# Batched matrix product minus a tensor, with fp16 operands

A Trainium2 kernel in Tile, and a series of changes to it. Each change is traced through the code, then its result is given.

SP moves 64 row tiles through `x_ring` (16 slots) and `so_ring` (32 slots); `so_ring` stages the weights, holds `sub_value` and then holds the output. ScalarE casts each tile of `x` to fp16, and PE, or VectorE for the pairs in `ON_DVE`, transposes it as fp32 words that each carry two fp16 values. PE then runs sixteen matmuls per tile into one of three PSUM slots, and VectorE subtracts `sub_value` from the sum, writing in place in `so_ring`. All of this is hand-ordered inside `tc.tile_critical`: nine `counter` semaphores order the engines, and transfers increment `lane` semaphores, which are handed out again only when every earlier tag on them is in `known`. At the end SP waits for the lanes that are not yet known to have landed.

## The reference

~~~python
import numpy as np
def setup_inputs():
    batch, m, k, n = 16, 512, 1024, 768
    return {
        "x": np.random.randn(batch, m, k).astype(np.float32),
        "weight": np.random.randn(k, n).astype(np.float32),
        "sub_value": np.random.randn(batch, m, n).astype(np.float32),
    }
def reference(x: np.ndarray, weight: np.ndarray, sub_value: np.ndarray) -> np.ndarray:
    return (np.matmul(x, weight) - sub_value).astype(np.float32)
import numpy as _np_drawn
_drawn = setup_inputs
def setup_inputs():
    _np_drawn.random.seed(147538502)
    return _drawn()
~~~

## The kernel

This version passes the check below.

~~~python
from contextlib import ExitStack
import concourse.bass as bass
import concourse.tile as tile
from concourse import bass_utils, mybir
from concourse._compat import with_exitstack
from concourse.masks import make_identity
P = 128
Q = 32
F32 = mybir.dt.float32
F16 = mybir.dt.float16
S = 8
NX, NSO = 16, 32
N16, NXT, NPT, NPO = 4, 5, 2, 3
N16P, NXTP = 2, 2
TA = 2
CA = 2
LEAD_DVE = 7
PER = 4
HEAD = 3
ON_DVE = frozenset(range(18, 60, 6))
LOOP = None
TRANSFERS = [
    ('x', 0, 1), ('w', 0, 1), ('x', 1, 1), ('w', 1, 1), ('x', 2, 1), ('w', 2, 1),
    ('w', 3, 1), ('x', 3, 2), ('s', 0, 1), ('x', 5, 3), ('s', 1, 3), ('x', 8, 3),
    ('s', 4, 4), ('x', 11, 5), ('s', 8, 8), ('x', 16, 8), ('x', 24, 3), ('s', 16, 8),
    ('x', 27, 5), ('o', 0, 8), ('s', 24, 8), ('x', 32, 8), ('s', 32, 8), ('o', 8, 8),
    ('x', 40, 8), ('s', 40, 8), ('x', 48, 8), ('o', 16, 8), ('o', 24, 8), ('s', 48, 8),
    ('x', 56, 8), ('s', 56, 8), ('o', 32, 8), ('o', 40, 8), ('o', 48, 8), ('o', 56, 4),
    ('o', 60, 2), ('o', 62, 1), ('o', 63, 1),
]
class Queue:
    def __init__(self, nc, engine):
        self.nc, self.engine, self.ops, self.seen = nc, engine, [], {}
    def add(self, make, waits=(), then=None, always=False):
        need = []
        for sem, value in waits:
            if value > 0 and (always or self.seen.get(sem.name, 0) < value):
                self.seen[sem.name] = value
                need.append((sem, value))
        self.ops.append((make, need, then))
    def emit(self, ops, value=lambda sem, v: v, after=lambda sem: None):
        for make, need, then in ops:
            for sem, v in need[:-1]:
                self.engine.wait_ge(sem, value(sem, v))
                after(sem)
            ins = make()
            if need:
                sem, v = need[-1]
                ins.wait_op(sem, value(sem, v), "sem-ge")
                after(sem)
            if then:
                ins.then_inc(*then)
    def emit_loop(self, bodies):
        first, second = bodies[0], bodies[1]
        sems, firsts, steps = {}, {}, {}
        for one in bodies:
            assert [[s.name for s, _ in n] for _, n, _ in one] == [[s.name for s, _ in n] for _, n, _ in first]
        for make, need, then in first:
            for sem, v in need:
                sems[sem.name] = sem
                firsts.setdefault(sem.name, []).append(v)
        later = {}
        for make, need, then in second:
            for sem, v in need:
                later.setdefault(sem.name, []).append(v)
        grow = {s: later[s][0] - firsts[s][0] for s in firsts}
        for n, one in enumerate(bodies):
            at = {s: iter(v) for s, v in firsts.items()}
            for _, need, _ in one:
                for sem, v in need:
                    assert v == next(at[sem.name]) + n * grow[sem.name]
        for s, v in firsts.items():
            steps[s] = [b - a for a, b in zip(v, v[1:] + [v[0] + grow[s]])]
        regs = {s: self.engine.alloc_register(f"at_{s}") for s in sems}
        for s, r in regs.items():
            self.engine.reg_mov(r, firsts[s][0])
        left = {s: iter(v) for s, v in steps.items()}
        def after(sem):
            step = next(left[sem.name])
            if step:
                self.engine.reg_add(regs[sem.name], regs[sem.name], step)
        with self.engine.Fori(0, len(bodies)):
            self.emit(first, value=lambda sem, v: regs[sem.name], after=after)
@with_exitstack
def kernel_body(
    ctx: ExitStack,
    tc: tile.TileContext,
    x: bass.AP,
    weight: bass.AP,
    sub_value: bass.AP,
    out: bass.AP,
):
    nc = tc.nc
    x_flat = x.flatten_outer_dims()
    sub_flat = sub_value.flatten_outer_dims()
    out_flat = out.flatten_outer_dims()
    M_TOT, K = x_flat.shape
    _, N = weight.shape
    n_mt = M_TOT // P
    NS = N // 2
    KW = K // 2
    n_c = KW // P
    x_s = x_flat.rearrange("(s p j) k -> s p j k", p=P, j=S)
    sub_s = sub_flat.rearrange("(s p j) n -> s p j n", p=P, j=S)
    out_s = out_flat.rearrange("(s p j) n -> s p j n", p=P, j=S)
    w_c = weight.rearrange("(c p r) n -> c p r n", p=P, r=2)
    section = ctx.enter_context(ExitStack())
    section.enter_context(tc.tile_critical(no_gpsimd_drain=True))
    def sbuf(name, shape, dtype):
        return ctx.enter_context(nc.sbuf_tensor(name, shape, dtype)).ap()
    def psum(name, shape, dtype):
        return ctx.enter_context(nc.psum_tensor(name, shape, dtype)).ap()
    ident = sbuf("ident", [P, P], F32)
    w_sb = sbuf("w_sb", [P, n_c, 2, N], F16)
    x_ring = sbuf("x_ring", [P, NX, K], F32)
    so_ring = sbuf("so_ring", [P, NSO, N], F32)
    x16_b = sbuf("x16_b", [P, N16, K], F16)
    xt_b = sbuf("xt_b", [P, NXT, K], F16)
    x16p_b = sbuf("x16p_b", [P, N16P, 2, K], F16)
    xtp_b = sbuf("xtp_b", [P, NXTP, 2, K], F16)
    idle_w = sbuf("idle_w", [P, P], F16)
    idle_x = sbuf("idle_x", [P, 512], F16)
    pt_b = psum("pt_b", [P, NPT, K], F16)
    po_b = psum("po_b", [P, NPO, 2, 512], F32)
    counter = {}
    for name in ("ident", "idle", "w", "cast", "evac", "pair", "turn", "mul", "finish"):
        counter[name] = tc.alloc_semaphore(name)
    so_far = dict.fromkeys(counter, 0)
    def count(name):
        so_far[name] += 1
        return (counter[name], 1)
    sp, pe = Queue(nc, nc.sync), Queue(nc, nc.tensor)
    act, dve, pool = Queue(nc, nc.scalar), Queue(nc, nc.vector), Queue(nc, nc.gpsimd)
    pool.add(lambda: nc.gpsimd.memset(ident, 0.0), then=count("ident"))
    pool.add(lambda: nc.gpsimd.affine_select(
        out=ident, in_=ident, compare_op=mybir.AluOpType.not_equal, fill=1.0, base=0,
        pattern=[[-1, P]], channel_multiplier=1,
    ), waits=[(counter["ident"], 1)], then=count("ident"))
    ready = (counter["pair"], counter["evac"])
    def loaded_matmul(out, weights, moving, start, stop):
        with nc.discard():
            full = nc.tensor.matmul(out, weights, moving, start=start, stop=stop).ins
        return nc.tensor.add_instruction(mybir.InstMatmult(
            name=nc.get_next_instruction_name(), engine=full.engine, ins=list(full.ins), outs=list(full.outs),
            start_tensor_calc=full.start_tensor_calc, stop_tensor_calc=full.stop_tensor_calc,
            tile_size=full.tile_size, tile_position=full.tile_position, ldweights=False,
        ))
    landed = {}
    cast_at, evac_at, pair_at, turn_at, mul_at, finish_at, w_at = {}, {}, {}, {}, {}, {}, {}
    slot = {}
    used = dict.fromkeys(("x16", "xt", "x16p", "xtp", "pt", "po"), 0)
    holder = {}
    def take(pool_name, n, mi):
        b = used[pool_name] % n
        used[pool_name] += 1
        slot[pool_name, mi] = b
        before = holder.get((pool_name, b))
        holder[pool_name, b] = mi
        return b, before
    todo = list(TRANSFERS)
    done = {"w": set(), "x": set(), "s": set(), "o": set(), "cast": set(), "finish": set()}
    staged = {}
    lanes = []
    of_x, of_s, of_o = {}, {}, {}
    known = set()
    def lane(tag):
        for one in lanes:
            if one["tags"] <= known:
                break
        else:
            one = {"sem": tc.alloc_semaphore(f"lane{len(lanes)}"), "value": 0, "tags": set()}
            lanes.append(one)
        one["value"] += 16
        one["tags"].add(tag)
        return one["sem"], one["value"]
    def issue():
        nonlocal known
        while todo:
            kind, at, n = todo[0]
            span = set(range(at, at + n))
            old = {t - NX if kind == "x" else t - NSO for t in span}
            need, by = {
                "w": (set(), "o"),
                "x": ({t for t in old if t >= 0}, "cast"),
                "s": ({t for t in old if t >= 0}, "o"),
                "o": (span, "finish"),
            }[kind]
            if not need <= done[by]:
                return
            todo.pop(0)
            done[kind] |= span
            if kind == "w":
                first = NSO - 2 * (n_c - at)
                st = so_ring[:, first : first + 2]
                sem, value = lane((kind, at))
                sp.add(lambda st=st, at=at: nc.sync.dma_start(out=st, in_=w_c[at]), then=(sem, 16))
                for r in range(2):
                    dve.add(
                        lambda at=at, r=r, st=st: nc.vector.tensor_copy(out=w_sb[:, at, r], in_=st[:, r]),
                        waits=[(sem, value)], then=count("w"),
                    )
                    staged[first + r] = so_far["w"]
                w_at[at] = so_far["w"]
                continue
            ring, size, view = {
                "x": (x_ring, NX, x_s), "s": (so_ring, NSO, sub_s), "o": (so_ring, NSO, out_s)
            }[kind]
            here = ring[:, at % size : at % size + n]
            there = view[at // S][:, at % S : at % S + n]
            waits = []
            if kind == "x" and need:
                waits.append((counter["cast"], max(cast_at[t] for t in need)))
                last = max(need, key=lambda t: cast_at[t])
                known |= {tag for t, tag in of_x.items() if t in cast_at and cast_at[t] <= cast_at[last]}
            if kind == "s":
                for t in need:
                    waits.append(landed["o", t])
                    known.add(of_o[t])
                for t in span:
                    if t % NSO in staged:
                        waits.append((counter["w"], staged.pop(t % NSO)))
                        known |= {("w", c) for c in w_at if w_at[c] <= waits[-1][1]}
            if kind == "o":
                waits.append((counter["finish"], max(finish_at[t] for t in need)))
                known |= {of_s[t] for t in finish_at if finish_at[t] <= max(finish_at[u] for u in need)}
            sem, value = lane((kind, at))
            for t in span:
                landed[kind, t] = (sem, value)
                {"x": of_x, "s": of_s, "o": of_o}[kind][t] = (kind, at)
            if kind == "o":
                here, there = there, here
            sp.add(lambda here=here, there=there: nc.sync.dma_start(out=here, in_=there), waits, (sem, 16))
    def cast(mi):
        assert mi in done["x"]
        done["cast"].add(mi)
        x_in = x_ring[:, mi % NX]
        first = mi - mi % 2
        waits = [landed["x", mi]]
        if first in ON_DVE:
            if mi == first:
                b, before = take("x16p", N16P, mi)
                if before is not None:
                    waits.append((counter["pair"], pair_at[before]))
            to = x16p_b[:, slot["x16p", first], mi - first]
        else:
            b, before = take("x16", N16, mi)
            if before is not None:
                waits.append((counter["turn"], turn_at[before]))
            to = x16_b[:, b]
        act.add(lambda: nc.scalar.copy(out=to, in_=x_in), waits, count("cast"))
        cast_at[mi] = so_far["cast"]
        issue()
    def transposes(mi):
        def one(c):
            def f():
                waits = []
                if c == 0:
                    b, before = take("pt", NPT, mi)
                    waits.append((counter["cast"], cast_at[mi]))
                    if before is not None:
                        waits.append((counter["evac"], evac_at[before]))
                b = slot["pt", mi]
                words = pt_b[:, b].bitcast(F32)[:, c * P : (c + 1) * P]
                from_ = x16_b[:, slot["x16", mi]].bitcast(F32)[:, c * P : (c + 1) * P]
                last = c == n_c - 1
                pe.add(lambda: nc.tensor.transpose(words, from_, ident), waits, count("turn") if last else None)
                if last:
                    turn_at[mi] = so_far["turn"]
                    d, before = take("xt", NXT, mi)
                    waits = [(counter["turn"], turn_at[mi])]
                    if before is not None:
                        waits.append((counter["mul"], mul_at[before]))
                    act.add(lambda: nc.scalar.copy(out=xt_b[:, d], in_=pt_b[:, b]), waits, count("evac"))
                    evac_at[mi] = so_far["evac"]
            return f
        return [one(c) for c in range(n_c)]
    def transposes_dve(mi):
        x16 = x16p_b[:, slot["x16p", mi]].bitcast(F32).rearrange("p j (c q) -> p (j c) q", c=n_c)
        blocks = [(a, b) for a in range(P // Q) for b in range(P // Q)]
        def one(n, a, b):
            def f():
                waits = []
                if n == 0:
                    d, before = take("xtp", NXTP, mi)
                    waits.append((counter["cast"], cast_at[mi + 1]))
                    if before is not None:
                        waits.append((counter["mul"], mul_at[before + 1]))
                xt = xtp_b[:, slot["xtp", mi]].bitcast(F32).rearrange("p j (c m) -> p (j c) m", c=n_c)
                last = n == len(blocks) - 1
                dve.add(lambda: nc.vector.transpose(
                    xt[b * Q : (b + 1) * Q, :, a * Q : (a + 1) * Q],
                    x16[a * Q : (a + 1) * Q, :, b * Q : (b + 1) * Q],
                ), waits, count("pair") if last else None)
                if last:
                    pair_at[mi] = so_far["pair"]
            return f
        return [one(n, a, b) for n, (a, b) in enumerate(blocks)]
    def matmuls(mi, c):
        first = mi - mi % 2
        on_dve = first in ON_DVE
        waits = []
        if c == 0:
            b, before = take("po", NPO, mi)
            waits.append((counter["pair"], pair_at[first]) if on_dve else (counter["evac"], evac_at[mi]))
            if before is not None:
                waits.append((counter["finish"], finish_at[before]))
        if mi <= HEAD:
            waits.append((counter["w"], w_at[c]))
        xt = xtp_b[:, slot["xtp", first], mi - first] if on_dve else xt_b[:, slot["xt", mi]]
        po = po_b[:, slot["po", mi]]
        for r in range(2):
            weights = xt[:, 2 * P * c + r : 2 * P * (c + 1) : 2]
            pe.add(lambda weights=weights: nc.tensor.ldweights(weights, tile_position=(0, 0)), [w for w in waits if w[0] in ready])
            waits = [w for w in waits if w[0] not in ready]
            for h in range(2):
                last = c == n_c - 1 and r == 1 and h == 1
                pe.add(lambda r=r, h=h, weights=weights: loaded_matmul(
                    po[:, h, :NS],
                    weights,
                    w_sb[:, c, r, h * NS : (h + 1) * NS],
                    start=(c == 0 and r == 0),
                    stop=(c == n_c - 1 and r == 1),
                ), waits, count("mul") if last else None)
                waits = []
        if c == n_c - 1:
            mul_at[mi] = so_far["mul"]
    def finish(mi):
        assert mi in done["s"]
        done["finish"].add(mi)
        o = so_ring[:, mi % NSO].rearrange("p (h n) -> p h n", h=2)
        po = po_b[:, slot["po", mi]]
        dve.add(lambda: nc.vector.tensor_tensor(
            out=o, in0=po[:, :, :NS], in1=o, op=mybir.AluOpType.subtract
        ), [landed["s", mi], (counter["mul"], mul_at[mi])], count("finish"))
        finish_at[mi] = so_far["finish"]
        issue()
    issue()
    starts = len(dve.ops)
    dve.add(lambda: nc.vector.memset(idle_w, 0.0), then=count("idle"))
    dve.add(lambda: nc.vector.memset(idle_x, 0.0), then=count("idle"))
    dve.ops = dve.ops[starts:] + dve.ops[:starts]
    def idle(n):
        for _ in range(n):
            pe.add(
                lambda: nc.tensor.matmul(po_b[:, NPO - 1, 0], idle_w, idle_x, start=True, stop=True),
                [(counter["idle"], 2)],
            )
    def lead(mi):
        return LEAD_DVE if mi - mi % 2 in ON_DVE else TA + CA
    def transpose_tile(mi):
        for f in transposes(mi):
            f()
    idle(13)
    cast(0)
    pe.add(lambda: nc.tensor.matmul(po_b[:, NPO - 1, 0], idle_w, idle_x, start=True, stop=True), [(counter["ident"], 2)])
    transpose_tile(0)
    idle(5)
    matmuls(0, 0)
    cast(1)
    transpose_tile(1)
    idle(4)
    matmuls(0, 1)
    matmuls(1, 0)
    matmuls(1, 1)
    cast(2)
    transpose_tile(2)
    idle(3)
    matmuls(0, 2)
    matmuls(1, 2)
    for c in range(3):
        matmuls(2, c)
    cast(3)
    transpose_tile(3)
    for mi in range(HEAD):
        matmuls(mi, 3)
        finish(mi)
    for mi in range(HEAD + 1, HEAD + TA):
        cast(mi)
        transpose_tile(mi)
    for mi in range(HEAD + TA, n_mt):
        if mi - lead(mi) < HEAD:
            cast(mi)
    waiting = []
    marks = {}
    for mi in range(HEAD, n_mt):
        marks[mi] = len(pe.ops)
        if LOOP and mi >= LOOP[0] and (mi - LOOP[0]) % LOOP[1] == 0 and mi <= LOOP[0] + LOOP[1] * LOOP[2]:
            pe.seen.clear()
        t = mi + TA
        tr = transposes(t) if t < n_mt and t - t % 2 not in ON_DVE else []
        for c in range(n_c):
            matmuls(mi, c)
            if tr:
                tr[c]()
        for t in range(mi, n_mt):
            if t - lead(t) == mi:
                cast(t)
        finish(mi)
        if mi + LEAD_DVE - 1 in ON_DVE:
            waiting += transposes_dve(mi + LEAD_DVE - 1)
        for f in waiting[:PER]:
            f()
        del waiting[:PER]
    assert not todo
    marks[n_mt] = len(pe.ops)
    for q in (sp, act, dve, pool):
        q.emit(q.ops)
    if LOOP:
        first, size, times = LOOP
        pe.emit(pe.ops[: marks[first]])
        ends = [marks[first + size * n] for n in range(times + 1)]
        pe.emit_loop([pe.ops[a:b] for a, b in zip(ends, ends[1:])])
        pe.emit(pe.ops[ends[-1] :])
    else:
        pe.emit(pe.ops)
    left = [one for one in lanes if not one["tags"] <= known]
    last = next(one for one in left if of_o[n_mt - 1] in one["tags"])
    for one in left:
        if one is not last:
            nc.sync.wait_ge(one["sem"], one["value"])
    section.close()
    with tc.tile_critical(sync_engine=mybir.EngineType.SP, no_gpsimd_drain=True):
        nc.sync.wait_ge(last["sem"], last["value"])
_INS = ['x', 'weight', 'sub_value']
_OUTS = [((16, 512, 768), 'float32')]
def kernel(**inputs):
    import numpy as _np
    import concourse.bacc as _bacc
    import concourse.tile as _tile
    from concourse import mybir as _mybir
    from concourse.bass_utils import run_bass_kernel_spmd as _run
    nc = _bacc.Bacc("TRN2", target_bir_lowering=False, num_devices=1)
    arrays, args = {}, []
    for name in _INS:
        a = _np.ascontiguousarray(inputs[name])
        if a.dtype.kind in "iu":
            a = a.astype(_np.int64)
        arrays[f"in_{name}_dram"] = a
        args.append(nc.dram_tensor(f"in_{name}_dram", a.shape, _mybir.dt.from_np(a.dtype), kind="ExternalInput").ap())
    for i, (shape, dtype) in enumerate(_OUTS):
        dt = _mybir.dt.from_np(_np.dtype(dtype))
        args.append(nc.dram_tensor(f"out_{i}_dram", shape, dt, kind="ExternalOutput").ap())
    with _tile.TileContext(nc) as tc:
        kernel_body(tc, *args)
    r = _run(nc, [arrays], core_ids=[0])
    got = tuple(r.results[0][f"out_{i}_dram"] for i in range(len(_OUTS)))
    return got[0]
~~~

## The check

Each version is built for the chip and then run in the instruction-level simulator with its race detector on. The run must end, and the outputs must be finite and agree with the reference within bounds. A version can fail by a data race (a PSUM bank conflict among them), a semaphore race, a deadlock, NaN or inf, wrong values, a read of memory that it has not written, or a refusal by the build. The simulator fills memory that was never written with NaN and refuses most reads of bytes that still belong to an earlier tile. Tile gives a tile its slot at its first write; tiles of one tag take their slots in the order in which the code first writes them, while other ready work may be reordered; a deadlock over slots is found when the kernel is built.

## Change 1, to the kernel above

~~~diff
--- before.py
+++ after.py
@@ -104,8 +104,7 @@
     sub_s = sub_flat.rearrange("(s p j) n -> s p j n", p=P, j=S)
     out_s = out_flat.rearrange("(s p j) n -> s p j n", p=P, j=S)
     w_c = weight.rearrange("(c p r) n -> c p r n", p=P, r=2)
-    section = ctx.enter_context(ExitStack())
-    section.enter_context(tc.tile_critical(no_gpsimd_drain=True))
+    ctx.enter_context(tc.tile_critical(no_gpsimd_drain=True))
     def sbuf(name, shape, dtype):
         return ctx.enter_context(nc.sbuf_tensor(name, shape, dtype)).ap()
     def psum(name, shape, dtype):
@@ -160,21 +159,7 @@
     todo = list(TRANSFERS)
     done = {"w": set(), "x": set(), "s": set(), "o": set(), "cast": set(), "finish": set()}
     staged = {}
-    lanes = []
-    of_x, of_s, of_o = {}, {}, {}
-    known = set()
-    def lane(tag):
-        for one in lanes:
-            if one["tags"] <= known:
-                break
-        else:
-            one = {"sem": tc.alloc_semaphore(f"lane{len(lanes)}"), "value": 0, "tags": set()}
-            lanes.append(one)
-        one["value"] += 16
-        one["tags"].add(tag)
-        return one["sem"], one["value"]
     def issue():
-        nonlocal known
         while todo:
             kind, at, n = todo[0]
             span = set(range(at, at + n))
@@ -189,15 +174,15 @@
                 return
             todo.pop(0)
             done[kind] |= span
+            sem = tc.alloc_semaphore(f"{kind}{at}")
             if kind == "w":
                 first = NSO - 2 * (n_c - at)
                 st = so_ring[:, first : first + 2]
-                sem, value = lane((kind, at))
                 sp.add(lambda st=st, at=at: nc.sync.dma_start(out=st, in_=w_c[at]), then=(sem, 16))
                 for r in range(2):
                     dve.add(
                         lambda at=at, r=r, st=st: nc.vector.tensor_copy(out=w_sb[:, at, r], in_=st[:, r]),
-                        waits=[(sem, value)], then=count("w"),
+                        waits=[(sem, 16)], then=count("w"),
                     )
                     staged[first + r] = so_far["w"]
                 w_at[at] = so_far["w"]
@@ -210,23 +195,16 @@
             waits = []
             if kind == "x" and need:
                 waits.append((counter["cast"], max(cast_at[t] for t in need)))
-                last = max(need, key=lambda t: cast_at[t])
-                known |= {tag for t, tag in of_x.items() if t in cast_at and cast_at[t] <= cast_at[last]}
             if kind == "s":
                 for t in need:
-                    waits.append(landed["o", t])
-                    known.add(of_o[t])
+                    waits.append((landed["o", t], 16))
                 for t in span:
                     if t % NSO in staged:
                         waits.append((counter["w"], staged.pop(t % NSO)))
-                        known |= {("w", c) for c in w_at if w_at[c] <= waits[-1][1]}
             if kind == "o":
                 waits.append((counter["finish"], max(finish_at[t] for t in need)))
-                known |= {of_s[t] for t in finish_at if finish_at[t] <= max(finish_at[u] for u in need)}
-            sem, value = lane((kind, at))
             for t in span:
-                landed[kind, t] = (sem, value)
-                {"x": of_x, "s": of_s, "o": of_o}[kind][t] = (kind, at)
+                landed[kind, t] = sem
             if kind == "o":
                 here, there = there, here
             sp.add(lambda here=here, there=there: nc.sync.dma_start(out=here, in_=there), waits, (sem, 16))
@@ -235,7 +213,7 @@
         done["cast"].add(mi)
         x_in = x_ring[:, mi % NX]
         first = mi - mi % 2
-        waits = [landed["x", mi]]
+        waits = [(landed["x", mi], 16)]
         if first in ON_DVE:
             if mi == first:
                 b, before = take("x16p", N16P, mi)
@@ -331,7 +309,7 @@
         po = po_b[:, slot["po", mi]]
         dve.add(lambda: nc.vector.tensor_tensor(
             out=o, in0=po[:, :, :NS], in1=o, op=mybir.AluOpType.subtract
-        ), [landed["s", mi], (counter["mul"], mul_at[mi])], count("finish"))
+        ), [(landed["s", mi], 16), (counter["mul"], mul_at[mi])], count("finish"))
         finish_at[mi] = so_far["finish"]
         issue()
     issue()
@@ -405,6 +383,9 @@
     marks[n_mt] = len(pe.ops)
     for q in (sp, act, dve, pool):
         q.emit(q.ops)
+    for t in range(n_mt):
+        if t == 0 or landed["o", t] is not landed["o", t - 1]:
+            nc.sync.wait_ge(landed["o", t], 16)
     if LOOP:
         first, size, times = LOOP
         pe.emit(pe.ops[: marks[first]])
@@ -413,14 +394,6 @@
         pe.emit(pe.ops[ends[-1] :])
     else:
         pe.emit(pe.ops)
-    left = [one for one in lanes if not one["tags"] <= known]
-    last = next(one for one in left if of_o[n_mt - 1] in one["tags"])
-    for one in left:
-        if one is not last:
-            nc.sync.wait_ge(one["sem"], one["value"])
-    section.close()
-    with tc.tile_critical(sync_engine=mybir.EngineType.SP, no_gpsimd_drain=True):
-        nc.sync.wait_ge(last["sem"], last["value"])
 _INS = ['x', 'weight', 'sub_value']
 _OUTS = [((16, 512, 768), 'float32')]
 def kernel(**inputs):
~~~

The change gives every transfer its own semaphore in place of the reused lanes, and puts SP's waits for all output transfers inside a single critical section. Two things are to be checked: whether every consumer waits for 16 on the semaphore of the very transfer it depends on, and whether the loop over `landed["o", t]` makes SP wait for each output transfer before the section closes.

`issue` runs `tc.alloc_semaphore(f"{kind}{at}")` once per entry of `TRANSFERS`, which gives 39 names beside the nine in `counter`. These 48 fit in the 256 on the core, of which some are reserved. Each `dma_start` adds 16 to its own semaphore. `landed[kind, t] = sem` stores that semaphore for every tile of the span; `cast`, `finish` and the reload of an `"s"` slot wait for 16 on it, and the weight copies wait on `(sem, 16)` directly. No second transfer feeds any of these semaphores, so 16 means that this very transfer has landed.

`n_mt` is 64, and the output entries start at tiles 0, 8, 16, 24, 32, 40, 48, 56, 60, 62 and 63. Tiles of one entry share one object, so the `is not` test adds a wait at exactly those eleven starts. The waits stand behind SP's 39 transfers and inside the section. PE is emitted later in the text but has its own instruction stream, so SP's waits hold back no matmul on which `finish` depends.

Verdict: it passes the check.

Result: the version passed the check.

## Change 2, to the kernel above

~~~diff
--- before.py
+++ after.py
@@ -192,7 +192,6 @@
             if kind == "w":
                 first = NSO - 2 * (n_c - at)
                 st = so_ring[:, first : first + 2]
-                sem, value = lane((kind, at))
                 sp.add(lambda st=st, at=at: nc.sync.dma_start(out=st, in_=w_c[at]), then=(sem, 16))
                 for r in range(2):
                     dve.add(
~~~

The change removes the `lane((kind, at))` call from the weight branch of `issue`, which leaves `sem` and `value` there to earlier assignments. Two things are to be checked: whether each `tensor_copy` into `w_sb` waits for a count that only its own weight transfer can complete, and whether each lane's recorded `value` equals the sum of the increments issued on its semaphore.

The first entry, `('x', 0, 1)`, sets `sem, value` to `lane0` and 16. The next, `('w', 0, 1)`, now assigns neither, so its transfer also adds 16 to `lane0`, and VectorE's copy out of `so_ring[:, 24]` waits for 16 there. Both transfers span 128 partitions and use 16 DMA engines. By the Trainium skill's DMA page an engine's increment lands only after its earlier writes, so on each engine x's +1 precedes w's. When `lane0` first reads 16, at most eight of the sixteen can come from the weights. The wait can open while at least half of the engines have not yet reported their part of slots 24 and 25, and the copy then reads bytes of `so_ring` that nothing has written.

The recorded values are wrong as well. After the four weight entries, `lane1` holds 16 but receives 32; `lane2` holds 16 but receives 48, from `x` 2, `w` 2 and `w` 3. `Queue.add` drops the wait for `w` 3 entirely, because `seen` already holds 16 for `lane2`. These faults come later on VectorE's queue than the first weight copy.

Verdict: it reads memory that it has not written, or goes out of bounds.

Result: the version read memory that it had not written, or went out of bounds.

~~~text
RuntimeError: Attempt to read data for sbuf tensor so_ring (id: 9) accessed memory that's uninitialized
~~~

## Change 3, to the kernel above

~~~diff
--- before.py
+++ after.py
@@ -413,14 +413,11 @@
         pe.emit(pe.ops[ends[-1] :])
     else:
         pe.emit(pe.ops)
-    left = [one for one in lanes if not one["tags"] <= known]
-    last = next(one for one in left if of_o[n_mt - 1] in one["tags"])
-    for one in left:
-        if one is not last:
-            nc.sync.wait_ge(one["sem"], one["value"])
     section.close()
     with tc.tile_critical(sync_engine=mybir.EngineType.SP, no_gpsimd_drain=True):
-        nc.sync.wait_ge(last["sem"], last["value"])
+        for one in lanes:
+            if not one["tags"] <= known:
+                nc.sync.wait_ge(one["sem"], one["value"])
 _INS = ['x', 'weight', 'sub_value']
 _OUTS = [((16, 512, 768), 'float32')]
 def kernel(**inputs):
~~~

The change moves all the closing lane waits out of the main critical section into the second one, which SP runs after `section.close()`. Two things are to be checked: whether the main section may close while output transfers from `so_ring` are still in flight, and whether the loop makes SP wait for the full `value` of every lane whose tags are not all in `known`.

`so_ring` is entered on `ctx`, not on `section`, so `section.close()` leaves the critical section while the tensor stays allocated until `kernel_body` returns. After the close, the code issues nothing but `wait_ge`. The last write into `so_ring` is `finish(63)`, and every output transfer waits for the `finish` count of its tiles before it reads them. Transfers still in flight at the close therefore read slots that no later instruction overwrites.

`lane` adds 16 to `value` for each transfer that adds 16 to the semaphore, so `value` is the full count. The tags of `('o', 0, 8)` to `('o', 24, 8)` enter `known` when the reloads of `s` 32 to 63 wait for them. The seven entries from `('o', 32, 8)` to `('o', 63, 1)` never enter it. A lane with such a tag fails `one["tags"] <= known`, so it is not handed out again, and the loop waits for its whole `value`. A skipped lane carries only tags whose landing is already implied by a wait. The kernel above already keeps the wait for `last` in such a second section and passes, so SP runs that section behind the first; it reaches these waits behind its own transfers and holds the end until the outputs land.

Verdict: it passes the check.

Result: the version passed the check.
